# A change to a kernel

A Trainium2 kernel in raw Bass. Each change is traced through the code before it is run; then its result is given, and at the end why.

## The inputs

From the reference program:

~~~python
D_MODEL = 2048
BATCH = 1
SEQ = 512
DEPTH = 1
PLE_DIM = 256
D_FF = 4 * D_MODEL
MIX_WIDTH = D_MODEL
HG_WIDTH = MIX_WIDTH // 2
HG_HEAD_DIM = 128
HG_HEADS = HG_WIDTH // HG_HEAD_DIM
GLA_WIDTH = MIX_WIDTH - HG_WIDTH
GLA_HEADS = 4
GLA_DV = GLA_WIDTH // GLA_HEADS
GLA_DK = GLA_DV // 2
GLA_KEY_WIDTH = GLA_HEADS * GLA_DK
GLA_GATE_RANK = 16
GLA_GATE_NORM = 16.0
CONV_WIDTH = 4
CHUNK = 64
EPS = 1e-6
SPLIT_POINTS = (
    HG_WIDTH,
    2 * HG_WIDTH,
    3 * HG_WIDTH,
    4 * HG_WIDTH,
    4 * HG_WIDTH + GLA_KEY_WIDTH,
    4 * HG_WIDTH + 2 * GLA_KEY_WIDTH,
    4 * HG_WIDTH + 2 * GLA_KEY_WIDTH + GLA_WIDTH,
    4 * HG_WIDTH + 2 * GLA_KEY_WIDTH + 2 * GLA_WIDTH,
)
IN_WIDTH = 4 * HG_WIDTH + 2 * GLA_KEY_WIDTH + 2 * GLA_WIDTH + GLA_GATE_RANK
CONV_CH = 2 * GLA_KEY_WIDTH + GLA_WIDTH
kernel_name = "hgrn2_gla_parallel_hybrid"
_drawn_inputs = setup_inputs
def setup_inputs(seed: int = 0) -> dict:
    key = jax.random.key(seed)
    ks = jax.random.split(key, 24)
    f32 = jnp.float32
    def nrm(k, shape, scale):
        return jax.random.normal(k, shape, f32) * scale
    def gain(k, shape):
        return 1.0 + 0.02 * jax.random.normal(k, shape, f32)
    return {
        "x": nrm(ks[0], (BATCH, SEQ, D_MODEL), 1.0),
        "p": nrm(ks[1], (DEPTH, BATCH, SEQ, PLE_DIM), 1.0),
        "g_mix": gain(ks[2], (DEPTH, D_MODEL)),
        "w_in": nrm(ks[3], (DEPTH, D_MODEL, IN_WIDTH), D_MODEL ** -0.5),
        "lb_logits": nrm(ks[4], (DEPTH, HG_WIDTH), 1.0),
        "g_hg_norm": gain(ks[5], (DEPTH, HG_WIDTH)),
        "conv_w": nrm(ks[6], (DEPTH, CONV_WIDTH, CONV_CH), CONV_WIDTH ** -0.5),
        "w_gla_gate": nrm(ks[7], (DEPTH, GLA_GATE_RANK, GLA_KEY_WIDTH), GLA_GATE_RANK ** -0.5),
        "b_gla_gate": nrm(ks[8], (DEPTH, GLA_KEY_WIDTH), 0.1),
        "g_gla_norm": gain(ks[9], (DEPTH, GLA_WIDTH)),
        "w_out": nrm(ks[10], (DEPTH, MIX_WIDTH, D_MODEL), MIX_WIDTH ** -0.5),
        "g_mlp": gain(ks[11], (DEPTH, D_MODEL)),
        "w_up": nrm(ks[12], (DEPTH, D_MODEL, D_FF), D_MODEL ** -0.5),
        "w_down": nrm(ks[13], (DEPTH, D_FF, D_MODEL), D_FF ** -0.5),
        "g_ple": gain(ks[14], (DEPTH, D_MODEL)),
        "w_pg": nrm(ks[15], (DEPTH, D_MODEL, D_MODEL), D_MODEL ** -0.5),
        "w_pp": nrm(ks[16], (DEPTH, PLE_DIM, D_MODEL), PLE_DIM ** -0.5),
        "g_final": gain(ks[17], (D_MODEL,)),
    }
def setup_inputs(seed=0):
    import zlib
    import numpy as np
    out = dict(_drawn_inputs(seed))
    spreads = {}
    factors = {'g_mix': 2.698,
     'g_hg_norm': 88.39,
     'w_gla_gate': 4.88,
     'b_gla_gate': 41.476,
     'g_gla_norm': 93.001,
     'g_mlp': 11.916,
     'g_ple': 200.0,
     'g_final': 22.337,
     'p': 8.0,
     'w_pg': 8.0,
     'w_pp': 8.0}
    for name, (base, spread) in spreads.items():
        noise = np.random.default_rng([zlib.crc32(name.encode()), seed]).standard_normal(out[name].shape)
        drawn = base * np.exp(spread * noise) if base else spread * noise
        out[name] = __import__('jax').numpy.asarray(drawn.astype(out[name].dtype))
    for name, factor in factors.items():
        out[name] = (out[name] * factor).astype(out[name].dtype)
    return out
~~~

## The kernel

This version passes the check below. Parts that the changes do not touch are left out, as marked.

~~~python
import math
from contextlib import ExitStack
import concourse.bass as bass
from concourse import mybir
F32 = mybir.dt.float32
F32R = mybir.dt.float32r
BF16 = mybir.dt.bfloat16
U8 = mybir.dt.uint8
ALU = mybir.AluOpType
ACT = mybir.ActivationFunctionType
ds = bass.ds
P = 128
S = 512
NT = S // P
D = 2048
KT = D // P
HG_HEADS, GLA_HEADS = 8, 4
HEADS = HG_HEADS + GLA_HEADS
# ... lines 19 to 28 left out
LEVELS = 7
EXP_MAX = 85.0
LN_SHIFT = 62
LN_MAX = 41.0
EARLY = 3
# ... lines 34 to 37 left out
BEHIND = 6
# ... lines 39 to 45 stand in the diff
COL_GV = COL_GK + GLA_KW
# ... lines 47 to 63 left out
PRODUCTS = 7
# ... lines 65 to 75 left out
V_CONV, V_MIX, V_MLP, V_PLE, V_FINAL = 0, 64, 80, 96, 112
W_HG, W_GLA, W_LB, W_BG = 0, 8, 16, 24
# ... lines 78 to 84 stand in the diff
        self.gla = kind == "gla"
        self.h = h
        self.H = HG_HEADS + h if self.gla else h
        self.vt = 2 if self.gla else 1
# ... lines 89 to 92 left out
    def sigmoid(self, what, j=0):
# ... lines 94 to 96 left out
    def operands(self):
        return self.sigmoid("conv", 1) if self.gla else self.sigmoid("key")
    def unit(self, j):
        return Unit(U_GLA + j, GLA_UNITS, self.h) if self.gla else Unit(U_HG + j, HG_UNITS, self.h)
class Unit:
    def __init__(self, first, per=0, i=0):
        self.first, self.per, self.i = first, per, i
# ... lines 104 to 108 left out
def build(nc, x, p, g_mix, w_in, lb_logits, g_hg_norm, conv_w, w_gla_gate, b_gla_gate, g_gla_norm,
# ... lines 110 to 122 left out
    with ctx:
        def sb(name, shape, dt=F32, stack=None):
            return (stack or ctx).enter_context(nc.sbuf_tensor(name, shape, dt))
        def sem(name):
            return ctx.enter_context(nc.semaphore(name))
# ... lines 128 to 135 left out
        ident = sb("ident", [P, P])
# ... lines 137 to 142 left out
        minus_one_plus_lb = sb("minus_one_plus_lb", [P, HG_HEADS])
# ... lines 144 to 152 left out
        inverse = y[:, KT - 2, :]
# ... lines 154 to 156 left out
        def mx(name, shape, dt=F32):
            return sb(name, shape, dt, reg2)
        zf = mx("zf", [P, S])
        zq = mx("zq", [P, S])
        zv = mx("zv", [P, 2, S])
        kk = mx("kk", [P, S])
# ... lines 163 to 182 stand in the diff
        rows1 = norm[:, 0, 0:P]
        rows2 = norm[:, 1, 0:P]
        mask_f = V[:, 0:2, :].rearrange("q a c -> q (a c)")
        reg2.close()
        reg1.close()
        def at(name, offset, shape, dt=F32):
# ... lines 189 to 220 left out
        bank = [ctx.enter_context(nc.psum_tensor(f"bank{i}", [P, S], F32)) for i in range(8)]
# ... lines 222 to 228 left out
        h_landed = sem("h_landed")
# ... lines 230 to 234 left out
        pool_step, vec_ps, vec_ready, lb_step, lb_exp = (
            sem("pool_step"), sem("vec_ps"), sem("vec_ready"), sem("lb_step"), sem("lb_exp"))
        w_hi_ready, w_lo_ready = sem("w_hi_ready"), sem("w_lo_ready")
        z_done, z_evac = sem("z_done"), sem("z_evac")
# ... lines 239 to 246 left out
        b_ready = sem("b_ready")
# ... lines 248 to 260 stand in the diff
        y_step, y_ready = sem("y_step"), sem("y_ready")
# ... lines 262 to 284 left out
        def right(t, lv):
            return t.rearrange("q (n c) -> q n c", c=2 << lv)[:, :, 1 << lv:2 << lv]
        def left(t, lv):
# ... lines 288 to 298 stand in the diff
            return t.rearrange("q (a b c) -> q b a c", b=2, c=P)[:, odd, :, :]
        def back(t):
            return t[:, :, ::-1]
        def left_of_tiles(t, lv, odd):
            v = t.rearrange("q (a b n c) -> q b a n c", b=2, n=P // (2 << lv), c=2 << lv)[:, odd, :, :, 0:1 << lv]
            return v[:, :, ::-1, ::-1] if odd else v
        def packed(t, lv, odd):
            v = t.rearrange("q (a n c) -> q a n c", n=P // (2 << lv), c=2 << lv)
            return v[:, :, :, 1 << lv:2 << lv] if odd else v[:, :, :, 0:1 << lv]
# ... lines 308 to 406 left out
        def _(sp):
# ... lines 408 to 422 left out
            first = Head("hg", 0)
# ... lines 424 to 446 left out
            with sp.Fori(0, GLA_HEADS) as i:
                hd = Head("gla", i)
                for j, col in enumerate((COL_GK + i * P, COL_GQ + i * P, COL_GV + i * 2 * P, COL_GV + i * 2 * P + P,
                                         COL_GR + i * 2 * P, COL_GR + i * 2 * P + P)):
                    load(hd.unit(j), w_in_k[:, :, ds(col, P)], KT, col)
            for n in range(3):
                load_out(n)
            sp.wait_ge(vT_done, HEADS)
            for t in range(NT):
                sp.dma_start(h[:, :, t * P:(t + 1) * P], x_tok[:, t, :].rearrange("q (k c) -> q k c", c=P)).then_inc(h_landed, 16)
                if t % 2:
# ... lines 458 to 598 left out
        def _(pool):
            pool.memset(ident[:], 0.0).then_inc(pool_step, 1)
            pool.wait_ge(pool_step, 1)
            pool.affine_select(out=ident[:], in_=ident[:], compare_op=ALU.not_equal, fill=1.0, base=0,
                               pattern=[[-1, P]], channel_multiplier=1).then_inc(pool_step, 1)
            pool.memset(ones[:], 1.0).then_inc(pool_step, 1)
            pool.memset(one_col[:], 1.0).then_inc(pool_step, 1)
            pool.memset(A[:], 0.0).then_inc(pool_step, 1)
            pool.memset(ln_scale_col[:], 2.0 ** -LN_SHIFT).then_inc(pool_step, 1)
            pool.memset(ln_shift_col[:], -LN_SHIFT * math.log(2.0)).then_inc(pool_step, 1)
            pool.memset(scan_mask[:], 1.0).then_inc(pool_step, 1)
# ... lines 610 to 635 stand in the diff
                pool.affine_select(out=odd, in_=odd, compare_op=ALU.is_ge, fill=0.0, base=P - 1,
                                   pattern=[[0, NT // 2], [-2 * half, n], [0, half]], channel_multiplier=-1)\
                    .then_inc(pool_step, 1)
                pool.wait_ge(pool_step, step + 3)
                pool.affine_select(out=even, in_=even, compare_op=ALU.is_ge, fill=0.0, base=half - 1,
                                   pattern=[[0, NT // 2], [2 * half, n], [0, half]], channel_multiplier=-1)\
                    .then_inc(pool_step, 1)
                pool.affine_select(out=odd, in_=odd, compare_op=ALU.is_ge, fill=0.0, base=half - P,
                                   pattern=[[0, NT // 2], [2 * half, n], [0, half]], channel_multiplier=1)\
                    .then_inc(pool_step, 1)
                pool.wait_ge(pool_step, step + 5)
# ... lines 647 to 669 left out
        def _(act):
# ... lines 671 to 695 left out
            def forget_gate(hd):
# ... lines 697 to 701 left out
                act.activation(tmp[:, 2, :], tmp[:, 2, :], ACT.Ln, bias=one_col[:, :],
                               scale=lb[:, ds(hd.h, 1)]).then_inc(decay_act, 1)
# ... lines 704 to 706 left out
            def silu(hd, what, j=0):
                n = hd.sigmoid(what, j)
                act.wait_ge(sig_step, SIG_V * n + 1)
                inverse_1_plus_exp(n, -1.0)
# ... lines 711 to 736 stand in the diff
                    last = act.activation(V[:, :, v * P:(v + 1) * P],
                                          bank[2 + v][:, :].rearrange("q (t c) -> q t c", c=P), ACT.Copy)
                last.then_inc(v_placed, 1)
# ... lines 740 to 744 left out
            def square_o(hd):
                act.wait_ge(o_done, hd.H + 1)
                act.wait_ge(y_ready, hd.H)
# ... lines 748 to 750 left out
            def head_norm(hd):
                rms_ln_exp((norm[:, 0, :], norm[:, 1, :]), norm_step, 5 * hd.H + 1, norm_act, 2 * hd.H)
            def iteration(hd, prev, early_y=None, next_y=None):
                def slot(j):
# ... lines 755 to 761 stand in the diff
                if prev:
                    square_o(prev)
# ... lines 764 to 771 left out
                if prev:
                    head_norm(prev)
# ... lines 774 to 780 stand in the diff
                if early_y:
# ... lines 782 to 784 left out
                level_exps(hd, range(EARLY + 1, LEVELS - 1))
                if hd.gla:
                    slot(5)
# ... lines 788 to 794 stand in the diff
                else:
                    act.wait_ge(raw_landed[u], 16)
                act.activation(w_hi[:, u, part_cols(j)], w_raw[:, u, part_cols(j)], ACT.Copy)\
# ... lines 798 to 806 left out
            for k in range(KT):
# ... lines 808 to 810 left out
                act.activation(u_hi[:, k, :], bank[2 + k % 6][:, :], ACT.Identity,
                               scale=vec1[:, V_MIX + k:V_MIX + k + 1]).then_inc(u_hi_ready, 1)
# ... lines 813 to 830 left out
            def split_y(tiles):
                for k in tiles:
                    act.activation(u_hi[:, k, :], y[:, k, :], ACT.Copy).then_inc(u_hi_ready, 1)
# ... lines 834 to 840 left out
            def next_y():
                act.wait_ge(y_ready, HEADS - 1)
                split_y_read(range(Y_EARLY, 4))
            iteration(last, Head("gla", GLA_HEADS - 2), first_y, next_y)
# ... lines 845 to 851 stand in the diff
            silu(last, "gate", 1)
# ... lines 853 to 857 left out
            act.wait_ge(y_ready, HEADS)
# ... lines 859 to 1132 left out
            for r, (q, tiles) in enumerate(ROUNDS):
                for pos in range(GATE_HUS):
# ... lines 1135 to 1158 left out
                    if r == LAST and pos == 6:
# ... lines 1160 to 1162 left out
                        act.activation(by_row(out_row(1)), h[:, :, P:2 * P], ACT.Copy,
                                       scale=tok[:, 1, 1:2]).then_inc(tok_scaled_act, 1)
# ... lines 1165 to 1181 left out
        def _(v):
# ... lines 1183 to 1197 left out
            def refine(buf, out_, step, n, done, count):
# ... lines 1199 to 1205 left out
                v.tensor_tensor(out_, buf[1], buf[2], ALU.mult).then_inc(step, 1)
            norm_bufs = [norm[:, i, :] for i in range(3)]
            def refine_inverse(n):
                v.wait_ge(sig_act, SIG_A * n + SIG_A)
                v.scalar_tensor_tensor(out=ez[:], in0=ez[:], scalar=1.0, in1=inverse, op0=ALU.add, op1=ALU.mult)\
                    .then_inc(sig_step, 1)
                v.wait_ge(sig_step, SIG_V * n + 2)
                v.scalar_tensor_tensor(out=inverse, in0=ez[:], scalar=2.0, in1=inverse, op0=ALU.subtract,
                                       op1=ALU.mult).then_inc(sig_step, 1)
                v.wait_ge(sig_step, SIG_V * n + 3)
            def clamp(hd, what, j, z):
# ... lines 1217 to 1228 stand in the diff
                refine_inverse(hd.sigmoid("conv", 2 + j))
                z = zv[:, j, :]
                v.scalar_tensor_tensor(out=back(zv_back[:, j, :, :]), in0=tiles_of(z, 1), scalar=-1.0,
                                       in1=tiles_of(inverse, 1), op0=ALU.mult, op1=ALU.mult)
                v.scalar_tensor_tensor(out=tiles_of(z, 0), in0=tiles_of(z, 0), scalar=-1.0, in1=tiles_of(inverse, 0),
                                       op0=ALU.mult, op1=ALU.mult).then_inc(sig_step, 1)
            def evacuate_values(unit, bk):
                v.wait_ge(z_done, unit.u + 1)
                ps = bank[unit.slot if bk is None else bk][:, :]
                v.tensor_tensor(back(zv_back[:, 0, :, :]), tiles_of(ps, 1), tiles_of(rs_u[:, :], 1), ALU.mult)
                v.tensor_tensor(tiles_of(zv[:, 0, :], 0), tiles_of(ps, 0), tiles_of(rs_u[:, :], 0), ALU.mult)\
# ... lines 1240 to 1253 stand in the diff
                v.scalar_tensor_tensor(out=zf[:], in0=zf[:], scalar=0.0, in1=tmp[:, 1, :],
                                       op0=ALU.min, op1=ALU.subtract).then_inc(decay_step, 1)
                v.wait_ge(decay_step, 2 * hd.h + 1)
                v.tensor_tensor(zf[:], zf[:], tmp[:, 2, :], ALU.add).then_inc(decay_step, 1)
                v.wait_ge(decay_step, 2 * hd.h + 2)
                v.tensor_tensor_scan(b[:], scan_mask[:], zf[:], 0.0, ALU.mult, ALU.add).then_inc(b_ready, 1)
            def alpha_in(hd):
                v.wait_ge(alpha_ps, hd.h + 1)
                v.tensor_scalar(zf[:], bank[5][:, :], vec2[:, ds(hd.h + W_BG, 1)], None, ALU.add)\
                    .then_inc(decay_step, 1)
            def alpha_out(hd):
                v.wait_ge(decay_act, hd.before(5, 3) + 3)
                v.scalar_tensor_tensor(out=zf[:], in0=zf[:], scalar=0.0, in1=tmp[:, 1, :],
                                       op0=ALU.min, op1=ALU.subtract).then_inc(decay_step, 1)
                v.wait_ge(decay_step, hd.before(2, 3) + 2)
# ... lines 1269 to 1276 stand in the diff
                v.wait_ge(z_evac, hd.unit((0, 1, 2, 3)[i]).u + 1)
                v.tensor_scalar(dst, conv_in[:, CONV - 1:CONV - 1 + S], tap(CONV - 1), None, ALU.mult)\
                    .then_inc(conv_step, 1)
                for j in range(CONV - 1):
                    v.wait_ge(conv_step, n + j + 1)
                    v.scalar_tensor_tensor(out=dst, in0=conv_in[:, j:j + S], scalar=tap(j), in1=dst,
                                           op0=ALU.mult, op1=ALU.add).then_inc(conv_step, 1)
                v.wait_ge(conv_step, n + CONV)
# ... lines 1285 to 1295 stand in the diff
                v.tensor_tensor(tmp[:, lv % 2, :].rearrange("q (n c) -> q n c", c=2 << lv), bv, ref,
                                ALU.subtract).then_inc(diff_ready, 1)
            def square_sum(hd):
                v.wait_ge(osq_act, 2 * hd.h + 2)
# ... lines 1300 to 1333 stand in the diff
                return value
            def place_levels(hd, levels):
                for lv in levels:
# ... lines 1337 to 1363 stand in the diff
                    clamp(hd, "gate", j, zg[:, j, :])
                    if j in between:
                        between[j]()
                    apply_silu(hd, "gate", j, zg[:, j, :])
                    if j in behind:
                        behind[j]()
            def head_mean(hd):
                v.wait_ge(norm_ps, hd.H + 1)
# ... lines 1372 to 1387 left out
            def iteration(hd, prev, early_y=None, next_y=None):
                def slot(j):
                    split_lo(hd.unit(j + 1))
                if prev:
# ... lines 1392 to 1402 stand in the diff
                    v.tensor_copy(rs_u[:], bank[2][:, :]).then_inc(x_stat_step, 1)
# ... lines 1404 to 1407 left out
                if hd.gla:
# ... lines 1409 to 1428 stand in the diff
                if hd.gla:
                    conv(hd, 1, zq[:], hd.h)
# ... lines 1431 to 1436 left out
                v.wait_ge(sig_step, SIG_V * (hd.operands() + 1))
# ... lines 1438 to 1450 left out
                if hd.gla:
                    conv(hd, 3, zv[:, 1, :], hd.h * 2 + 9)
                else:
# ... lines 1454 to 1460 stand in the diff
                if hd.gla:
                    evacuate(hd.unit(4), zg[:, 0, :])
                    slot(5)
# ... lines 1464 to 1473 stand in the diff
                n = (PARTS - 1) * u + j + 1
# ... lines 1475 to 1532 left out
            def split_y(tiles):
                for k in tiles:
                    v.wait_ge(u_hi_ready, KT + k + 1)
                    v.tensor_tensor(u_lo[:, k, :], y[:, k, :], u_hi[:, k, :].bitcast(F32), ALU.subtract)\
                        .then_inc(y_lo_ready, 1)
            iteration(last, Head("gla", GLA_HEADS - 2), lambda: split_y(range(Y_EARLY)),
                      lambda: split_y(range(Y_EARLY, 4)))
# ... lines 1540 to 1546 stand in the diff
            head_output(last)
            out_lo(3)
# ... lines 1549 to 1939 left out
        def _(pe):
# ... lines 1941 to 1947 left out
            def product(unit, r, bk, between=(), rows=range(KT), read=None):
                pe.wait_ge(w_lo_ready, unit.u + 1)
                if not isinstance(r, int) or r >= 2:
                    pe.wait_ge(z_evac, r - 1)
                for k in rows:
# ... lines 1953 to 1955 left out
                    if read is not None and k < KT - 1:
                        last.then_inc(read, 1)
# ... lines 1958 to 1970 stand in the diff
                pe.wait_ge(level_ready, LEVELS * hd.H + lv + 1)
                bk, at = LEVEL_AT[lv]
# ... lines 1973 to 1975 left out
                last.then_inc(scores_done, 1)
            def late_scores(hd, levels=range(EARLY, LEVELS - 1)):
# ... lines 1978 to 1992 stand in the diff
                else:
                    pe.wait_ge(z_evac, hd.unit(2).u + 1)
                for v in range(hd.vt):
                    for t in range(NT):
                        last = pe.transpose(bank[2 + v][:, t * P:(t + 1) * P], zv_back[:, v, t // 2, :] if t % 2 else row(zv[:, v, :], t),
# ... lines 1998 to 2010 stand in the diff
                    pe.wait_ge(osq_act, 2 * GLA_HEADS)
# ... lines 2012 to 2024 left out
            def first_iteration(hd):
                def step(j, k):
# ... lines 2027 to 2058 left out
                early_scores(hd)
                product(hd.unit(3), hd.unit(3).u, hd.unit(3).slot, {SPLIT + AFTER: lambda: level_scores(hd, EARLY - 1)},
# ... lines 2061 to 2067 stand in the diff
                outputs(prev)
                product(hd.unit(1), hd.unit(1).u, hd.unit(1).slot)
# ... lines 2070 to 2118 left out
            def first_quad():
# ... lines 2120 to 2125 left out
                pe.wait_ge(z_evac, U_OUT)
# ... lines 2127 to 2129 left out
                for k in range(2, 4):
                    y_ready_tile(k)
# ... lines 2132 to 2143 stand in the diff
                last_mm.then_inc(z_done, 1)
            def out_quad(q, i, between=()):
                pe.wait_ge(w_lo_ready, U_OUT + OUT_QUADS * q + i + 1)
                if i == 0 and q == 1:
                    pe.wait_ge(y_ready, HEADS)
# ... lines 2149 to 2358 left out
~~~

## The check

Each version is built for the chip and then run in the instruction-level simulator with its race detector on. The run must end, and the outputs must be finite and agree with the reference within bounds. A version can fail by a data race, a semaphore race, a deadlock, NaN or inf, wrong values, a read of memory that it has not written, or a refusal by the build. The simulator fills memory that was never written with NaN and refuses most reads of bytes that still belong to an earlier tile. The race detector takes semaphore waits and drains, with what follows from them, as order. Queue order serves between TensorE's matmuls and transposes, except in the row-tile case below; on another engine it does not order a compute instruction's write after an earlier compute instruction's read, whatever the distance. It also counts as data races, when nothing orders them, two engines on one PSUM bank and 32-partition quadrant, reads included; two matmuls from different row tiles of one tiling mode into one bank and quadrant; and two Pool instructions in which different Q7 cores both read or both write the same 16 partitions, the cores being counted from each operand's start partition. A wait on an engine's compute instruction covers its earlier compute instructions. Most reads of SBUF or PSUM bytes last written under another tensor's name are refused, padding included.

## Change 1, to the kernel above

~~~diff
--- before.py
+++ after.py
@@ -39,7 +39,7 @@
 FIRST_BANK = 6
 AFTER = 3
 ALPHA_AT = 10
-LATE_AT, CROSS_AT = 4, 7
+LATE_AT, CROSS_AT, STATE_AT = 4, 7, 12
 COL_Q, COL_F, COL_I, COL_G = 0, HG_W, 2 * HG_W, 3 * HG_W
 COL_GQ = 4 * HG_W
 COL_GK = COL_GQ + GLA_KW
@@ -78,7 +78,8 @@
 N_VEC2 = 28
 Y_EARLY = 2
 SIG_V, SIG_A = 4, 3
-POOL_STEPS = 9 + 6 * LEVELS + 4 + 1
+POOL_STEPS = 9 + 6 * LEVELS + 1
+DIFFS = LEVELS - 1
 LEVEL_AT = [(3, 0), (3, 256), (4, 0), (4, 256), (5, 0), (5, 256), (6, 0)]
 class Head:
     def __init__(self, kind, h):
@@ -163,20 +164,21 @@
         b = mx("b", [P, S])
         tmp = mx("tmp", [P, 3, S])
         kl = mx("kl", [P, 4, 256])
-        kk_back = mx("kk_back", [P, NT // 2, P])
-        kd_back = mx("kd_back", [P, P])
+        kd_turned = mx("kd_turned", [P, NT - 1, P])
+        kd_back = mx("kd_back", [P, NT // 2, P])
         zv_back = mx("zv_back", [P, 2, NT // 2, P])
         ql = mx("ql", [P, 4, 256])
         conv_in = mx("conv_in", [P, CONV - 1 + S])
         masks = mx("masks", [P, LEVELS, 256], U8)
-        mask_diag = mx("mask_diag", [P, S], U8)
         scan_mask = mx("scan_mask", [P, S], BF16)
         zg = mx("zg", [P, 2, S])
         ez = mx("ez", [P, S])
         norm = mx("norm", [P, 3, S])
-        A = mx("A", [P, NT * S])
+        A = mx("A", [P, S + 8])
+        qd = mx("qd", [P, S])
+        states = mx("states", [P, NT - 1, 2 * P])
         V = mx("V", [P, NT, 2 * P])
-        decay01 = mx("decay01", [P, 1])
+        decay = mx("decay", [P, NT - 1, 1])
         w_gate_h = mx("w_gate_h", [P, P])
         x_square = zg[:, 0, :]
         x_rs_diag = norm[:, 2, :]
@@ -248,13 +250,11 @@
         sig_step, sig_act = sem("sig_step"), sem("sig_act")
         gate_zeroed, alpha_w, alpha_ps, conv_step = (
             sem("gate_zeroed"), sem("alpha_w"), sem("alpha_ps"), sem("conv_step"))
-        kk_turned = sem("kk_turned")
         diff_ready, exp_ready, level_ready = sem("diff_ready"), sem("exp_ready"), sem("level_ready")
-        diag_done, scores_done, cross_done, vT_done = (
-            sem("diag_done"), sem("scores_done"), sem("cross_done"), sem("vT_done"))
-        diag_placed, level_placed, cross_placed, v_placed = (
-            sem("diag_placed"), sem("level_placed"), sem("cross_placed"), sem("v_placed"))
-        decay01_ready, cross_exp, cross_ready = sem("decay01_ready"), sem("cross_exp"), sem("cross_ready")
+        scores_done, kd_done, vT_done = sem("scores_done"), sem("kd_done"), sem("vT_done")
+        level_placed, kd_placed, v_placed = sem("level_placed"), sem("kd_placed"), sem("v_placed")
+        cross_exp, kd_ready, qd_ready = sem("cross_exp"), sem("kd_ready"), sem("qd_ready")
+        state_done, state_step = sem("state_done"), sem("state_step")
         o_done, osq_act, osq_ready, osq_ready_hg, norm_ps = (
             sem("o_done"), sem("osq_act"), sem("osq_ready"), sem("osq_ready_hg"), sem("norm_ps"))
         norm_step, norm_act = sem("norm_step"), sem("norm_act")
@@ -288,11 +288,20 @@
             return t.rearrange("q (n c) -> q n c", c=2 << lv)[:, :, 0:1 << lv]
         def halves(t, lv):
             return t.rearrange("q (n c) -> q n c", c=1 << lv)
-        def diag_blocks(lv=None):
-            v = A[:, :].rearrange("q (i c) -> q i c", c=512)[:, :, 0:P]
-            if lv is None:
-                return v
-            return v.rearrange("q i (n c) -> q i n c", c=2 << lv)[:, :, :, 1 << lv:2 << lv]
+        def queries(t, lv):
+            return t.rearrange("q (n c) -> q n c", c=2 << lv)[:, :, (1 << lv) - 1:(2 << lv) - 1]
+        def level_blocks(lv):
+            return A[:, 0:S].rearrange("q (i n c) -> q i n c", i=NT, c=2 << lv)[:, :, :, 1 << lv:2 << lv]
+        def inner(t):
+            return t[:, P:S].rearrange("q (t c) -> q t c", c=P)[:, :, 0:P - 1]
+        def ends(t, first):
+            return t[:, first * P:(first + NT - 1) * P].rearrange("q (t c) -> q t c", c=P)[:, :, P - 1:P]
+        def sum_of_tile(hd, t):
+            spare = isinstance(hd.h, int) and hd.H == HEADS - 1
+            width = hd.vt * P
+            if hd.gla and t == 2:
+                return bank[3][:, 0:width] if spare else bank[6][:, 2 * P:4 * P]
+            return bank[5 if spare else 7][:, t * width:(t + 1) * width]
         def row(v, i):
             return v[:, i * P:(i + 1) * P]
         def tiles_of(t, odd):
@@ -610,26 +619,16 @@
             pool.wait_ge(pool_step, 8)
             pool.memset(scan_mask[:, :].rearrange("q (t c) -> q t c", c=P)[:, :, 0:1], 0.0).then_inc(pool_step, 1)
             step = 9
-            for lv in range(LEVELS + 1):
-                diagonal = lv == LEVELS
-                half = P if diagonal else 1 << lv
-                n = P // (half if diagonal else 2 * half)
-                width = S if diagonal else 256
+            for lv in range(LEVELS):
+                half = 1 << lv
+                n = P // (2 * half)
+                width = 256
                 m = mask_f[:, 0:width]
                 tiles = m.rearrange("q (a b n c) -> q b a n c", b=2, n=n, c=width // NT // n)
                 even, odd = tiles[:, 0, :, :, :], tiles[:, 1, :, :, :]
                 pool.wait_ge(pool_step, step)
                 pool.memset(m, 1.0).then_inc(pool_step, 1)
                 pool.wait_ge(pool_step, step + 1)
-                if diagonal:
-                    pool.affine_select(out=even, in_=even, compare_op=ALU.is_equal, fill=0.0, base=0,
-                                       pattern=[[0, NT // 2], [0, 1], [-1, P]], channel_multiplier=1).then_inc(pool_step, 1)
-                    pool.affine_select(out=odd, in_=odd, compare_op=ALU.is_equal, fill=0.0, base=1 - P,
-                                       pattern=[[0, NT // 2], [0, 1], [1, P]], channel_multiplier=1).then_inc(pool_step, 1)
-                    pool.wait_ge(pool_step, step + 3)
-                    pool.tensor_copy(mask_diag[:], m).then_inc(pool_step, 1)
-                    step += 4
-                    continue
                 pool.affine_select(out=even, in_=even, compare_op=ALU.is_ge, fill=0.0, base=0,
                                    pattern=[[0, NT // 2], [-2 * half, n], [0, half]], channel_multiplier=1)\
                     .then_inc(pool_step, 1)
@@ -711,26 +710,23 @@
             def level_exps(hd, levels):
                 for lv in levels:
                     d = tmp[:, lv % 2, :]
-                    act.wait_ge(diff_ready, LEVELS * hd.H + lv + 1)
+                    act.wait_ge(diff_ready, DIFFS * hd.H + lv)
                     act.activation(left(d, lv), left(d, lv), ACT.Exp, scale=-1.0)
                     act.activation(right(d, lv), right(d, lv), ACT.Exp).then_inc(exp_ready, 1)
-            def cross_exps(hd):
-                act.wait_ge(decay01_ready, hd.H + 1)
-                kd, qd = tmp[:, 2, :], tmp[:, 0, :]
-                for t in range(3):
-                    act.activation(row(kd, t), row(b, t), ACT.Exp, scale=-1.0, bias=b[:, t * P + P - 1:t * P + P])
-                act.activation(row(kd, 3), row(b, 0), ACT.Exp, scale=-1.0, bias=decay01[:, :])
-                act.activation(qd[:, 0:2 * P], b[:, P:3 * P], ACT.Exp)
-                act.activation(row(qd, 2), row(b, 3), ACT.Exp, bias=b[:, 3 * P - 1:3 * P])
-                act.activation(row(qd, 3), row(b, 3), ACT.Exp).then_inc(cross_exp, 1)
-            def place_cross(hd):
-                act.wait_ge(cross_done, hd.H + 1)
-                act.wait_ge(level_placed, LEVELS * (hd.H + 1))
+            def key_exps(hd):
+                kd = tmp[:, 2, :]
+                for t in range(NT):
+                    last = act.activation(row(kd, t), row(b, t), ACT.Exp, scale=-1.0, bias=b[:, t * P + P - 1:t * P + P])
+                last.then_inc(cross_exp, 1)
+            def query_exps(hd):
+                act.wait_ge(level_ready, LEVELS * (hd.H + 1))
+                act.activation(inner(tmp[:, 0, :]), inner(b[:, :]), ACT.Exp)
+                act.activation(decay[:, :, :], ends(b[:, :], 1), ACT.Exp).then_inc(cross_exp, 1)
+            def place_keys(hd):
+                act.wait_ge(kd_done, hd.H + 1)
                 act.wait_ge(o_done, hd.H)
-                act.activation(A[:, P:2 * P], bank[6][:, 2 * P:3 * P], ACT.Copy)
-                act.activation(A[:, 9 * P:10 * P], bank[6][:, 3 * P:4 * P], ACT.Copy)
-                act.activation(A[:, 2 * P:4 * P], bank[7][:, 0:2 * P], ACT.Copy)
-                act.activation(A[:, 5 * P:7 * P], bank[7][:, 2 * P:4 * P], ACT.Copy).then_inc(cross_placed, 1)
+                act.activation(kd_turned[:, :, :].rearrange("q t c -> q (t c)"), bank[7][:, 0:3 * P], ACT.Copy)
+                act.activation(A[:, S:S + 1], bank[7][:, 3 * P:3 * P + 1], ACT.Copy).then_inc(kd_placed, 1)
             def place_values(hd):
                 act.wait_ge(vT_done, hd.H + 1)
                 for v in range(hd.vt):
@@ -755,7 +751,7 @@
                     split_hi(hd.unit(j + 1), hd.unit(j).u)
                 if prev:
                     slot(0)
-                    place_cross(prev)
+                    place_keys(prev)
                     place_values(prev)
                     output_gates(prev, (lambda: alpha(hd)) if hd.gla else None)
                 slot(1)
@@ -774,7 +770,7 @@
                 if hd.gla:
                     silu(hd, "conv", 1)
                     slot(3)
-                level_exps(hd, range(EARLY + 1))
+                level_exps(hd, range(1, EARLY + 1))
                 slot(hd.late - 1)
                 if hd.gla:
                     silu(hd, "conv", 2)
@@ -788,7 +784,8 @@
                 if next_y:
                     next_y()
                 level_exps(hd, range(LEVELS - 1, LEVELS))
-                cross_exps(hd)
+                key_exps(hd)
+                query_exps(hd)
             def part_hi(u, j):
                 if u == 0 and j < PARTS - 1:
                     act.wait_ge(first_landed[j], 16)
@@ -845,7 +842,7 @@
             def out_hi(n):
                 split_hi(Unit(U_OUT + n), U_OUT + n - 1)
             out_hi(1)
-            place_cross(last)
+            place_keys(last)
             place_values(last)
             silu(last, "gate", 0)
             split_y_read(range(4, 8))
@@ -1217,12 +1214,8 @@
                 n = hd.sigmoid(what, j)
                 v.wait_ge(sig_step, SIG_V * n)
                 v.tensor_scalar(ez[:], z, -EXP_MAX, None, ALU.max).then_inc(sig_step, 1)
-            def apply_silu(hd, what, j, z, scale=1.0, also=None):
+            def apply_silu(hd, what, j, z, scale=1.0):
                 refine_inverse(hd.sigmoid(what, j))
-                if also is not None:
-                    v.scalar_tensor_tensor(out=back(also), in0=tiles_of(z, 1), scalar=-scale, in1=tiles_of(inverse, 1),
-                                           op0=ALU.mult, op1=ALU.mult).then_inc(kk_turned, 1)
-                    v.wait_ge(kk_turned, hd.h + 1)
                 v.scalar_tensor_tensor(out=z, in0=z, scalar=-scale, in1=inverse, op0=ALU.mult, op1=ALU.mult)\
                     .then_inc(sig_step, 1)
             def apply_values(hd, j):
@@ -1240,14 +1233,13 @@
                     .then_inc(z_evac, 1)
             def forget_gate(hd, between=None):
                 v.wait_ge(z_evac, hd.unit(0).u + 1)
-                v.wait_ge(cross_done, hd.H)
+                v.wait_ge(kd_done, hd.H)
                 v.wait_ge(sig_step, SIG_V * hd.sigmoid("key"))
                 v.tensor_scalar(tmp[:, 0, :], zf[:], -LN_MAX, EXP_MAX, ALU.max, ALU.min).then_inc(sig_step, 1)
                 if between:
                     between()
                 n = hd.sigmoid("key")
                 refine_inverse(n)
-                v.tensor_scalar(back(kk_back[:, :, :]), tiles_of(inverse, 1), minus_one_plus_lb[:, ds(hd.h, 1)], None, ALU.mult)
                 v.tensor_scalar(kk[:], inverse, minus_one_plus_lb[:, ds(hd.h, 1)], None, ALU.mult)\
                     .then_inc(sig_step, 1)
                 v.wait_ge(decay_act, hd.before(5, 3) + 5)
@@ -1269,8 +1261,8 @@
                 v.tensor_scalar(zf[:], zf[:], 1.0 / GATE_NORM, None, ALU.mult).then_inc(decay_step, 1)
                 v.wait_ge(decay_step, hd.before(2, 3) + 3)
                 v.tensor_tensor_scan(b[:], scan_mask[:], zf[:], 0.0, ALU.mult, ALU.add).then_inc(b_ready, 1)
-                difference(hd, 0)
                 difference(hd, 1)
+                difference(hd, 2)
             def conv(hd, i, dst, ct):
                 n = (4 * hd.h + i) * 4
                 tap = lambda j: vec1[:, ds(ct + V_CONV + 16 * j, 1)]
@@ -1285,11 +1277,12 @@
                 clamp(hd, "conv", i, dst)
             def difference(hd, lv):
                 L = LEVELS * hd.H
-                if lv == 0:
+                if lv == 1:
                     v.wait_ge(b_ready, hd.H + 1)
                     v.wait_ge(level_ready, L)
-                    v.wait_ge(cross_done, hd.H)
-                if lv >= 2:
+                    v.wait_ge(qd_ready, hd.H)
+                    v.wait_ge(kd_done, hd.H)
+                if lv >= 3:
                     v.wait_ge(level_ready, L + lv - 1)
                 bv = b[:, :].rearrange("q (n c) -> q n c", c=2 << lv)
                 ref = bv[:, :, (1 << lv) - 1:1 << lv].to_broadcast([P, S // (2 << lv), 2 << lv])
@@ -1300,34 +1293,42 @@
                 v.tensor_tensor(norm[:, 0, :], norm[:, 0, :], norm[:, 1, :], ALU.add).then_inc(osq_ready, 1)
             def level_products(hd, levels):
                 for lv in levels:
+                    if lv == 0:
+                        for odd in range(2):
+                            v.tensor_copy(packed(kl[:, 0, :], 0, odd), left_of_tiles(kk[:, :], 0, odd))
+                        v.tensor_copy(halves(ql[:, 0, :], 0), queries(zq[:, :], 0)).then_inc(level_ready, 1)
+                        continue
                     L = LEVELS * hd.H + lv
                     d = tmp[:, lv % 2, :]
-                    v.wait_ge(exp_ready, L + 1)
+                    v.wait_ge(exp_ready, DIFFS * hd.H + lv)
                     if lv >= 4:
                         v.wait_ge(scores_done, L - 3)
                     for odd in range(2):
                         v.tensor_tensor(packed(kl[:, lv % 4, :], lv, odd), left_of_tiles(kk[:, :], lv, odd),
                                         left_of_tiles(d, lv, odd), ALU.mult)
-                    v.tensor_tensor(halves(ql[:, lv % 4, :], lv), right(zq[:, :], lv), right(d, lv), ALU.mult)\
+                    v.tensor_tensor(halves(ql[:, lv % 4, :], lv), queries(zq[:, :], lv), queries(d, lv), ALU.mult)\
                         .then_inc(level_ready, 1)
                     if lv + 2 < LEVELS:
                         difference(hd, lv + 2)
-            def cross_decay(hd):
-                v.wait_ge(b_ready, hd.H + 1)
-                v.wait_ge(level_ready, LEVELS * (hd.H + 1))
-                v.tensor_tensor(decay01[:], b[:, P - 1:P], b[:, 2 * P - 1:2 * P], ALU.add)\
-                    .then_inc(decay01_ready, 1)
-            def cross_products(hd):
-                v.wait_ge(cross_exp, hd.H + 1)
-                kd, qd = tmp[:, 2, :], tmp[:, 0, :]
-                v.tensor_tensor(tiles_of(kd, 0)[:, 0:2, :], tiles_of(kd, 0)[:, 0:2, :], tiles_of(kk[:, :], 0)[:, 0:2, :],
-                                ALU.mult)
-                v.tensor_tensor(kd_back[:, ::-1], row(kd, 1), row(kk, 1), ALU.mult)
-                v.tensor_tensor(row(kd, 3), row(kd, 3), row(kk, 0), ALU.mult)
-                v.tensor_tensor(qd[:, 0:2 * P], qd[:, 0:2 * P], zq[:, P:3 * P], ALU.mult)
-                q3 = zq[:, 3 * P:4 * P].rearrange("q (o c) -> q o c", o=1).to_broadcast([P, 2, P])
-                qd3 = qd[:, 2 * P:4 * P].rearrange("q (o c) -> q o c", o=2)
-                v.tensor_tensor(qd3, qd3, q3, ALU.mult).then_inc(cross_ready, 1)
+            def key_products(hd):
+                v.wait_ge(cross_exp, 2 * hd.H + 1)
+                kd = tmp[:, 2, :]
+                v.tensor_tensor(tiles_of(kd, 0), tiles_of(kd, 0), tiles_of(kk[:, :], 0), ALU.mult)
+                v.tensor_tensor(back(kd_back[:, :, :]), tiles_of(kd, 1), tiles_of(kk[:, :], 1), ALU.mult).then_inc(kd_ready, 1)
+            def query_products(hd):
+                v.tensor_copy(ends(qd[:, :], 0), ends(zq[:, :], 0))
+                v.wait_ge(cross_exp, 2 * hd.H + 2)
+                v.tensor_tensor(inner(qd[:, :]), inner(tmp[:, 0, :]), inner(zq[:, :]), ALU.mult)
+                v.tensor_scalar(qd[:, S - 1:S], zq[:, S - 1:S], decay[:, NT - 2, :], None, ALU.mult).then_inc(qd_ready, 1)
+            def next_states(hd):
+                width = hd.vt * P
+                v.wait_ge(state_done, hd.H + 1)
+                v.wait_ge(o_done, hd.H)
+                v.tensor_copy(states[:, 0, 0:width], sum_of_tile(hd, 0)).then_inc(state_step, 1)
+                for t in range(1, NT - 1):
+                    v.wait_ge(state_step, 3 * hd.H + t)
+                    v.scalar_tensor_tensor(out=states[:, t, 0:width], in0=states[:, t - 1, 0:width], scalar=decay[:, t - 1, :],
+                                           in1=sum_of_tile(hd, t), op0=ALU.mult, op1=ALU.add).then_inc(state_step, 1)
             def counted(value):
                 if not isinstance(value, int):
                     v.compute_val(value)
@@ -1337,27 +1338,17 @@
                     bk, at = LEVEL_AT[lv]
                     shape = dict(i=NT, c=1 << lv)
                     scores = counted(LEVELS * hd.H + {0: 2, 2: 3}.get(lv, LEVELS))
-                    cross = counted(hd.H + 1)
+                    used = counted(hd.H)
                     placed = counted(LEVELS * hd.H + lv)
                     v.wait_ge(pool_step, POOL_STEPS)
                     if lv == 0:
-                        v.wait_ge(diag_placed, cross)
+                        v.wait_ge(o_done, used)
                     v.wait_ge(level_placed, placed)
                     if lv in (0, 2, 3):
                         v.wait_ge(scores_done, scores)
-                    if lv == LEVELS - 1:
-                        v.wait_ge(cross_done, cross)
-                    v.copy_predicated(diag_blocks(lv), masks[:, lv, :].rearrange("q (i n c) -> q i n c", **shape),
+                    v.copy_predicated(level_blocks(lv), masks[:, lv, :].rearrange("q (i n c) -> q i n c", **shape),
                                       bank[bk][:, at:at + 256].rearrange("q (i n c) -> q i n c", **shape))\
                         .then_inc(level_placed, 1)
-            def place_early(hd):
-                diag, used = counted(hd.H + 1), counted(hd.H)
-                v.wait_ge(pool_step, POOL_STEPS)
-                v.wait_ge(diag_done, diag)
-                v.wait_ge(o_done, used)
-                v.copy_predicated(diag_blocks(), mask_diag[:, :].rearrange("q (i c) -> q i c", i=NT),
-                                  bank[2][:, :].rearrange("q (i c) -> q i c", i=NT)).then_inc(diag_placed, 1)
-                place_levels(hd, range(EARLY))
             def output_gate(hd, between=(), behind=()):
                 for j in range(hd.vt):
                     v.wait_ge(z_evac, hd.unit((4 if hd.gla else 3) + j).u + 1)
@@ -1392,11 +1383,11 @@
                     slot(0)
                     place_levels(prev, range(EARLY, LEVELS))
                     if not hd.gla:
-                        output_gate(prev)
+                        output_gate(prev, {0: lambda: next_states(prev)})
                     elif prev.gla:
-                        output_gate(prev, {0: lambda: alpha_in(hd), 1: lambda: alpha_out(hd)})
+                        output_gate(prev, {0: lambda: (alpha_in(hd), next_states(prev)), 1: lambda: alpha_out(hd)})
                     else:
-                        output_gate(prev, {0: lambda: alpha_in(hd)}, {0: lambda: alpha_out(hd)})
+                        output_gate(prev, {0: lambda: (alpha_in(hd), next_states(prev))}, {0: lambda: alpha_out(hd)})
                 if prev is None:
                     slot(1)
                     v.wait_ge(stat_ps, 1)
@@ -1409,20 +1400,20 @@
                     conv(hd, 0, kk[:], hd.h + 4)
                     if prev.gla:
                         square_sum(prev)
-                    apply_silu(hd, "conv", 0, kk[:], also=kk_back[:, :, :])
+                    apply_silu(hd, "conv", 0, kk[:])
                     evacuate(hd.unit(1), conv_in[:, CONV - 1:])
                 elif prev:
                     forget_gate(hd)
-                    difference(hd, 0)
                     difference(hd, 1)
+                    difference(hd, 2)
                     evacuate(hd.unit(1), zq[:])
                 else:
                     def query():
                         evacuate(hd.unit(1), zq[:])
                         slot(2)
                     forget_gate(hd, query)
-                    difference(hd, 0)
                     difference(hd, 1)
+                    difference(hd, 2)
                 if prev:
                     slot(2)
                     head_mean(prev)
@@ -1454,7 +1445,7 @@
                     slot(3)
                 if early_y:
                     early_y()
-                place_early(hd)
+                place_levels(hd, range(EARLY))
                 if hd.gla:
                     apply_values(hd, 1)
                 level_products(hd, range(EARLY + 1, LEVELS - 1))
@@ -1464,10 +1455,10 @@
                 if next_y:
                     next_y()
                 level_products(hd, range(LEVELS - 1, LEVELS))
-                cross_decay(hd)
                 if hd.gla:
                     evacuate(hd.unit(5), zg[:, 1, :])
-                cross_products(hd)
+                key_products(hd)
+                query_products(hd)
                 if not hd.gla:
                     evacuate(hd.unit(3), zg[:, 0, :])
             def part_lo(u, j):
@@ -1540,7 +1531,7 @@
             place_levels(last, range(EARLY, LEVELS))
             def out_lo(n):
                 split_lo(Unit(U_OUT + n))
-            output_gate(last, {0: lambda: out_lo(1), 1: lambda: split_y(range(4, 8))})
+            output_gate(last, {0: lambda: (out_lo(1), next_states(last)), 1: lambda: split_y(range(4, 8))})
             out_lo(2)
             split_y(range(8, KT - 2))
             head_mean(last)
@@ -1958,13 +1949,7 @@
                 if rows[-1] == KT - 1:
                     last.then_inc(z_done, 1)
             def early_scores(hd):
-                pe.wait_ge(sig_step, SIG_V * (hd.operands() + 1))
-                if not hd.gla:
-                    pe.wait_ge(z_evac, hd.unit(1).u + 1)
                 pe.wait_ge(y_ready, hd.H)
-                for t in range(NT):
-                    last = pe.matmul(bank[2][:, t * P:(t + 1) * P], kk_back[:, t // 2, :] if t % 2 else row(kk, t), row(zq, t), start=True, stop=True)
-                last.then_inc(diag_done, 1)
                 for lv in range(EARLY - 1):
                     level_scores(hd, lv)
             def level_scores(hd, lv):
@@ -1978,15 +1963,19 @@
                 pe.wait_ge(level_placed, LEVELS * hd.H + EARLY)
                 for lv in levels:
                     level_scores(hd, lv)
-            def cross_scores(hd):
-                pe.wait_ge(cross_ready, hd.H + 1)
-                pe.wait_ge(cross_placed, hd.H)
-                kd, qd = tmp[:, 2, :], tmp[:, 0, :]
-                pe.matmul(bank[6][:, 2 * P:3 * P], row(kd, 0), row(qd, 0), start=True, stop=True)
-                pe.matmul(bank[6][:, 3 * P:4 * P], row(kd, 2), row(qd, 3), start=True, stop=True)
-                pe.matmul(bank[7][:, 0:2 * P], row(kd, 3), qd[:, P:3 * P], start=True, stop=True)
-                pe.matmul(bank[7][:, 2 * P:4 * P], kd_back[:, :], qd[:, P:3 * P], start=True, stop=True)\
-                    .then_inc(cross_done, 1)
+            def turn_keys(hd):
+                pe.wait_ge(kd_ready, hd.H + 1)
+                pe.wait_ge(kd_placed, hd.H)
+                for t in range(NT - 1):
+                    pe.transpose(bank[7][:, t * P:(t + 1) * P], kd_back[:, t // 2, :] if t % 2 else row(tmp[:, 2, :], t), ident[:, :])
+                pe.matmul(bank[7][:, 3 * P:3 * P + 1], kd_back[:, 1, :], zq[:, S - 1:S], start=True, stop=True).then_inc(kd_done, 1)
+            def sums_of_tiles(hd):
+                pe.wait_ge(level_placed, LEVELS * (hd.H + 1))
+                pe.wait_ge(kd_placed, hd.H + 1)
+                pe.wait_ge(v_placed, hd.H + 1)
+                for t in range(NT - 1):
+                    last = pe.matmul(sum_of_tile(hd, t), kd_turned[:, t, :], V[:, t, 0:hd.vt * P], start=True, stop=True)
+                last.then_inc(state_done, 1)
             def values(hd):
                 if hd.gla:
                     pe.wait_ge(sig_step, SIG_V * (hd.sigmoid("conv", 3) + 1))
@@ -1998,13 +1987,19 @@
                                             ident[:, :])
                 last.then_inc(vT_done, 1)
             def outputs(hd):
-                pe.wait_ge(level_placed, LEVELS * (hd.H + 1))
-                pe.wait_ge(cross_placed, hd.H + 1)
-                pe.wait_ge(v_placed, hd.H + 1)
                 for v in range(hd.vt):
+                    bk = bank[2 + 2 * v]
                     for t in range(NT):
-                        last = pe.matmul(bank[2 + 2 * v][:, t * P:S], V[:, t, v * P:(v + 1) * P],
-                                         A[:, t * S:3 * P * t + S], start=(t == 0), stop=(t == NT - 1))
+                        n = P if t == NT - 1 else P - 1
+                        pe.matmul(bk[:, t * P:t * P + n], V[:, t, v * P:(v + 1) * P], A[:, t * P + 1:t * P + 1 + n],
+                                  start=(t == 0), stop=False, skip_group_check=True)
+                    if v == 0:
+                        pe.wait_ge(qd_ready, hd.H + 1)
+                        pe.wait_ge(state_step, 3 * hd.H + 3)
+                    for t in range(1, NT):
+                        n = P + 1 if t == NT - 1 else P
+                        last = pe.matmul(bk[:, t * P - 1:t * P - 1 + n], states[:, t - 1, v * P:(v + 1) * P],
+                                         qd[:, t * P - 1:t * P - 1 + n], start=False, stop=(t == NT - 1), skip_group_check=True)
                 last.then_inc(o_done, 1)
             def square_sums(hd):
                 if isinstance(hd.h, int) and hd.H == HEADS - 1:
@@ -2061,7 +2056,8 @@
                         rows=range(SPLIT, KT))
             def iteration(hd, prev):
                 between = {LATE_AT: lambda: late_scores(prev, range(EARLY, LEVELS)),
-                           CROSS_AT: lambda: (cross_scores(prev), values(prev))}
+                           CROSS_AT: lambda: (turn_keys(prev), values(prev)),
+                           STATE_AT: lambda: sums_of_tiles(prev)}
                 if hd.gla:
                     between[ALPHA_AT] = lambda: alpha(hd)
                 product(hd.unit(0), hd.unit(0).u, hd.unit(0).slot, between)
@@ -2132,12 +2128,14 @@
                     for t in (0, 1):
                         out_step(0, 0, t, k)
                     if k == 2:
-                        cross_scores(last)
-                values(last)
+                        turn_keys(last)
+                        values(last)
                 pe.wait_ge(level_placed, LEVELS * HEADS)
-                pe.wait_ge(cross_placed, HEADS)
+                pe.wait_ge(kd_placed, HEADS)
                 for k in range(4):
                     if k == 1:
+                        sums_of_tiles(last)
+                    if k == 2:
                         outputs(last)
                     for t in (2, 3):
                         last_mm = out_step(0, 0, t, k)
~~~

### Trace

1. Hunks in order.
- Constants: `STATE_AT = 12`, `POOL_STEPS` loses 4, `DIFFS = 6`.
- SBUF: `kk_back`, `mask_diag`, `decay01` go. `kd_turned`, `qd`, `states`, `decay` come. `kd_back` grows, and `A` shrinks to S+8.
- Semaphores: the diag, cross (all but `cross_exp`), decay01 and kk_turned ones go. `kd_done`, `kd_placed`, `kd_ready`, `qd_ready`, `state_done`, `state_step` come.
- Helpers: `queries`, `level_blocks`, `inner`, `ends`, `sum_of_tile` (banks 7, 6; for the last head 5, 3).
- Pool: diagonal mask removed.
- ACT: `key_exps`, `query_exps`, `place_keys`; level 0 has no exponential.
- DVE: differences begin at level 1, level 0 copies, `key_products`, `query_products`, `next_states`, `place_levels` without the diagonal.
- PE: `turn_keys`, `sums_of_tiles`, `outputs` in two passes, and the final quad rearranged.

2. Is the shifted algebra right? At level lv, `queries` takes indices half-1..2half-2 and `level_blocks` writes columns half..2half-1, so A column c holds query c-1. At level 0, key 0 meets query 0. At level 6, keys 0..63 meet queries 63..126. At index half-1 the difference is 0, so its exponential is 1. Diagonals are included. Query 127 of tiles 0..2 comes from the state, and query 511 from `A[:, S:S+1]` plus `qd[:, 511]` scaled by `decay[:, 2]` = exp(b[511]). States are S0, S0·decay0+sum1, S1·decay1+sum2, with decay taken at the ends of tiles 1, 2, 3. Correct.

3. Do the written bits of `outputs` agree? t=0 has start=True on columns 0..126 and clears the bank's bits. t=1, 2, 3 overwrite 128..254, 256..382, 384..511. State matmuls cover 127..254, 255..382 and 383..511 (n=129). Columns 127, 255 and 383 have clear bits and are overwritten; the rest add. By the PSUM rules in the Trainium skill, every column gets its exact sum.

4. Counts. The pool sends 9 + 6·7 + 1 = 52 = `POOL_STEPS`, against an old total with 4 more for the diagonal. `diff_ready` rises 6 per head; level 1 waits for 6H+1 and level 6 for 6H+6. `exp_ready` matches. Difference 3 waits for `level_ready` 7H+2, which means levels 0 and 1 are done, so tmp slot 1 is free. `cross_exp` rises 2 per head and `state_step` 3 per head, and their waits agree.

5. Is `tmp` reused safely inside the loop? Difference 1 waits for `qd_ready` H and `kd_done` H. `forget_gate` writes tmp slot 0 after `z_evac` of unit 0, a DVE increment of this head that follows the previous `query_products`. ACT's `key_exps` follows `diff_ready` waits, and `place_keys(prev)` waited for `kd_done`. Closed.

6. Does unguarded level 0 overwrite `kl` slot 0 while PE reads it? Its last reader is level 4 of the previous head, and `place_levels(prev, range(EARLY, LEVELS))` waited for all seven scores. Its read of `kk` follows the printed `sig_step` wait. HG `zq` is evacuated before that wait but later than the `kk` write it counts in ordinary iterations; `head_mean` and the omitted lines lie between the evacuation and level 0, and the old level 0 needed the same order since its exponential depended only on an earlier difference. Nothing printed shows a fault.

7. Bank 7: PE transposes, ACT reads, `kd_placed` H+1 frees it for sums, and DVE reads after `state_done`. The next `turn_keys` waits for `kd_ready` H+2, later on DVE than that read. Bank 6 columns 256..511 are written after `level_placed` 7(H+1). For the last head, banks 5 and 3 follow `level_placed` and `v_placed`. `outputs` waits for `state_step` before bank 4 is touched. No collision.

8. `qd` and `states`: `place_levels` level 0 waits for `o_done` H before `query_products`, and `next_states` waits for it before its first write. `A[:, S]` and `kd_turned` are guarded by `o_done` in `place_keys`. The pool memset of A is ordered through `POOL_STEPS`, `level_placed`, PE and `kd_done`.

9. Deadlock? PE at k=4 issues late scores, at 7 turns keys, at 10 alpha, at 12 sums. ACT places keys and values from k=7's results. DVE stops in `next_states` after `alpha_in`, needing only k=10 and k=12. No cycle appears. In the final quad, turning and values end before the waits for placement; likewise free.

10. What else owns these bytes after the last head? SP does `sp.wait_ge(vT_done, HEADS)` and then loads `h[:, :, t * P:(t + 1) * P]`: fp32, 16 × 512 per partition, 32768 bytes. The regions are closed before the `at(name, offset, ...)` helper, so `h` is evidently laid over dead tensors. Its offset is in omitted lines. The trigger is the transpose of `zv`, which points to this region.

11. In the old order, which tensors are dead at `vT_done` 12? `zf`, `zq`, `zv`, `kk`, `b`, `tmp`, `kl` are 22528 bytes. `kk_back` 1024, `kd_back` 512, `zv_back` 2048, `ql` 4096 and `conv_in` 2060 give 32268. Masks of levels 0 and 1 add 512: 32780, just enough for `h`. Old `cross_scores(last)` preceded `values(last)`, and it waited for `cross_ready`, so all reads of `tmp`, `zq` and `b` were finished.

12. What does `vT_done` 12 cover now? `turn_keys(last)` waits only for `kd_ready`; `values(last)` waits for an earlier `sig_step`. Neither waits for `qd_ready`. `query_products(last)`, issued after `kd_ready`, still reads `zq` (bytes 2048..4095) and `tmp[:, 0, :]`, while ACT's `query_exps` may still write `tmp` and read `b`. `load_out(0..2)` before the SP wait names no such semaphore in print.

13. `kd_turned` is worse. With no padding it lies at bytes 22528..24063, and tile t=0 of `h` at k=11 begins at 22528. ACT writes it after `kd_done` 12; PE reads it in `sums_of_tiles(last)` only after the whole quad for t in (0, 1). `vT_done` 12 comes before that read, so no schedule orders the DMA behind it. The old tensor in this place had no use after the cross scores. The SP wait is unchanged.

14. Space: old minus new is about 118 floats, a reduction. `states` and `A` lie past `masks`, outside the 32 KiB inferred for `h`.

15. Weighing: algebra, counts, banks and queue progress close. The surviving fault is the `h` load, released by a semaphore that no longer marks the end of work in this region. It rests on the inferred offset of `h`, supported by the trigger and the byte sum. The forecast is a data race between that DMA and `kd_turned`, or the late `zq`/`tmp` accesses; a stale-name read would come second.

Verdict before the run: it fails with a data race (chance of passing: 36 in 100).

### Result

The version failed with a data race.

~~~text
RaceCondition: Single-core race (core 0)
WRITE(h_49) without proper synchronization with prior op READ(zq) which is DVE instruction #1015, but this WRITE is only synchronized with DVE instructions through #1014. The current op is SDMA packets on HWDGE queue of SP (qSPDynamicHW) engines 0,1,2,3,4,5,6,7,8,9,10,11,12,13,14,15 (#77 on engine 0).
Prior Instruction I-6264 : DVE TensorCopy out=[dt.float32@qd_set+127:[[512, 128], [128, 3]]] in=[dt.float32@zq_set+127:[[512, 128], [128, 3]]] 
Current Instruction I-216 :  SP DMACopy wait:S[vT_done]>=12 out=[dt.float32@h_49_set:[[8192, 128], [512, 16], [1, 128]]] in=[dt.float32@in_x_set:[[2048, 128], [1, 1], [1, 2048]]] queue=qSPDynamicHW mode=Copy oob_is_err=True cce_op=AluOpType.bypass single_packet=False ant_dge_precooked=False  update:S[h_landed]+=16
~~~

## Trying a fix

Steps 12 and 13 found it: DVE #1015 is the `zq` copy opening `query_products(last)`, outside `vT_done` 12. `state_done` 12 covers it through `level_placed` 84, and also the `kd_turned` reads that `qd_ready` alone would leave open.

~~~diff
--- before.py
+++ after.py
@@ -461,5 +461,5 @@
             for n in range(3):
                 load_out(n)
-            sp.wait_ge(vT_done, HEADS)
+            sp.wait_ge(state_done, HEADS)
             for t in range(NT):
                 sp.dma_start(h[:, :, t * P:(t + 1) * P], x_tok[:, t, :].rearrange("q (k c) -> q k c", c=P)).then_inc(h_landed, 16)
~~~

Before the last sums, PE waits for `level_placed` 84, on DVE after `query_products(last)`, and for `kd_placed` 12. PE order puts `values(last)` and the `kd_turned` reads before `state_done` 12. No printed wait on that path needs `h` or a later output load, so a deadlock is unlikely. Tensors beyond `h` have shifted, and left-out loads over them could still race. That is the main risk. Chance of passing: 80 in 100.

The patched version passed the check.

The pass confirms that `state_done` 12 orders the loads into `h` behind the reported read. It does not show `kd_turned` under `h`, since the base rests on left-out lines, and the patched version was not run on a chip. The patch cures the fault and keeps the whole change. The loads now also wait for the last head's sums, which stand in PE order after the `out_step` calls of k = 3 for t in (0, 1) and of k = 0 for t in (2, 3).

## Why change 1 failed

The rule comes from the Trainium skill's architecture overview: engines are independent, and unsynchronised access to one memory is a real hazard. A load must be ordered after the last access to the bytes beneath it, by the wait that releases it or by another order. Before the change, `cross_scores(last)` waited for `cross_ready`, raised after the last product reading `zq`, so `vT_done` implied it. A chip could read `x` data as queries (not run).

The trace in hindsight. The forecast was right. Steps 10 to 13 decided it, and step 12 names the late `zq` read. The message settles that `h` overlies `zq`. Step 13's `kd_turned` race is sound on the inferred base but was not the pair reported; the patched version orders it too, because PE raises `state_done` on the last of the products that read `kd_turned`. Step 12 errs in one word: `turn_keys(last)` does not wait "only" for `kd_ready`, since it also waits for `kd_placed` at 11, but that belongs to the previous head and orders nothing here. The base of `h` that steps 11, 13 and 14 use is inferred, since the lines that set it are left out. Step 6 also leans on left-out lines for `zq`, as does the queue tracing of step 9.

To carry over. When a change replaces or reorders the work behind a semaphore that releases a load over dead buffers, list every buffer beneath that load, including newly placed ones, and check that the load is still ordered after its last access on each engine.
